# A change to a kernel

A Trainium2 kernel in raw Bass. Each change is traced through the code before it is run; then its result is given, and at the end why.

## The inputs

From the reference program:

~~~python
D_MODEL = 1024
BATCH = 1
SEQ = 2048
DEPTH = 1
D_MIX = D_MODEL
D_ATTN = D_MIX // 2
D_POOL = D_MIX - D_ATTN
HEAD_DIM = 64
N_Q_HEADS = D_ATTN // HEAD_DIM
N_KV_HEADS = 2
Q_PER_KV = N_Q_HEADS // N_KV_HEADS
D_KV = N_KV_HEADS * HEAD_DIM
WINDOW = 128
BLOCK = 128
N_BUCKETS = 32
MAX_DISTANCE = 128
POOL_WINDOWS = (2, 4, 8, 16)
N_POOL_GROUPS = len(POOL_WINDOWS)
POOL_GROUP = D_POOL // N_POOL_GROUPS
D_IN = 2 * D_ATTN + 2 * D_KV + 2 * D_POOL
EPS = 1e-6
NEG = -1e30
D_A = D_MODEL
D_B = D_MODEL
D_MIX_2 = D_A + D_B
N_GROUPS_A = 8
N_HEADS_B = 8
HEAD_DIM_B = D_B // N_HEADS_B
CHUNK = 128
SHORT_CONV = 3
FILTER_EMB = 33
FILTER_HIDDEN = 64
DECAY_TARGET = 1e-2
FAST_DECAY_PCT = 0.3
SLOW_DECAY_PCT = 1.5
D_IN_2 = 4 * D_A + 3 * D_B
_drawn_inputs = setup_inputs
def setup_inputs(seed=0):
    out = dict(first_inputs(seed))
    for name, value in second_inputs(seed + 1).items():
        if name != "x":
            out[name + "_2"] = value
    return out
def setup_inputs(seed=0):
    import zlib
    import numpy as np
    out = dict(_drawn_inputs(seed))
    spreads = {}
    factors = {'attn_sink': 8.0,
     'conv_b_2': 200.0,
     'filt_w1_2': 179.26,
     'filt_b1_2': 200.0,
     'filt_freq1_2': 200.0,
     'filt_w2_2': 168.854,
     'filt_b2_2': 200.0,
     'filt_freq2_2': 200.0,
     'filt_w3_2': 164.152,
     'filt_b3_2': 200.0,
     'filt_freq3_2': 200.0,
     'filt_w_out_2': 157.571,
     'sgu_norm_w_2': 11.095,
     'sgu_norm_b_2': 27.904,
     'sgu_b_2': 5.165,
     'conv_w_2': 2.972,
     'hyena_skip_2': 3.103}
    for name, (base, spread) in spreads.items():
        noise = np.random.default_rng([zlib.crc32(name.encode()), seed]).standard_normal(out[name].shape)
        drawn = base * np.exp(spread * noise) if base else spread * noise
        out[name] = __import__('jax').numpy.asarray(drawn.astype(out[name].dtype))
    for name, factor in factors.items():
        out[name] = (out[name] * factor).astype(out[name].dtype)
    return out
~~~

## The kernel

This version passes the check below. Parts that the changes do not touch are left out, as marked.

~~~python
import math
from contextlib import ExitStack
import concourse.bass as bass
import numpy as np
from concourse import mybir
F32 = mybir.dt.float32
F32R = mybir.dt.float32r
ALU = mybir.AluOpType
ACT = mybir.ActivationFunctionType
AX_X = mybir.AxisListType.X
P = 128
D = 1024
S = 2048
# ... lines 14 to 44 left out
HID = 64
def filter_row(eng, dst, src, rows, r, loaded):
    k, n = (0, 0) if r == 0 else ((r + 2) // 3, (r + 2) % 3)
    for half in range(2):
        row = bass.AP(src.tensor, (n * rows + k) * S + 1024 * half, [[0, HID], [1, 1024]])
        eng.dma_start(dst[HID * half:HID * half + HID], row).then_inc(loaded, 16)
def OPS_OF(rows):
    return 10 * rows - 9
def ROWS_OF(rows):
    return 3 * rows - 2
# ... lines 55 to 63 left out
def filter_op(v, link, W, q, acc, bufs, rows, row_in, row_used, first_rows_in=None):
# ... lines 65 to 67 left out
    def row(r):
# ... lines 69 to 74 left out
        return rows[r % 4]
# ... lines 76 to 104 left out
def first_block(nc, ctx, A, M, WOH, WOL, FH, FL, PS, kept, x1_d, h1_d, h2_d, wv_d):
    def sem(name):
        return ctx.enter_context(nc.semaphore(name))
# ... lines 108 to 111 left out
    def region(base, *dims):
        return region_of(M, base, *dims)
# ... lines 114 to 120 left out
    IDENT = region(48128, P)
# ... lines 122 to 149 left out
    WT = region(36643, HID)
# ... lines 151 to 252 left out
    def first_sync(sp, ahead_of_last, behind_mix, behind_stores):
        xt = A["x"].rearrange("o (i p) d -> p (o i) d", p=P)
        def tokens(c):
            chunk = slice(X_CHUNKS[c], X_CHUNKS[c + 1])
            sp.dma_start(X[:, chunk, :], xt[:, chunk, :]).then_inc(x_in[c], 16)
        tokens(0)
        for dst, name in ((RELT[0:32, :], "c_bucket"), (RELM[0:H, :], "c_relmask"), (RELB[0:32, :], "rel_bias")):
            sp.dma_start(dst, A[name]).then_inc(rel_in, 16)
        sp.dma_start(IDENT, A["c_ident"]).then_inc(norm_in, 16)
# ... lines 262 to 274 left out
        for half in range(2):
            p = slice(HID * half, HID * half + HID)
# ... lines 277 to 339 left out
        for half in range(2):
            p = slice(HID * half, HID * half + HID)
# ... lines 342 to 349 left out
        def rsqrt(dst, src, count, done, n=1):
# ... lines 351 to 365 left out
    def first_scalar(s, ahead_of_scale, ahead_of_square, behind_square):
        def scale_odd(i):
            s.wait_ge(rstd_done, i + 1)
            s.activation(X[:, i], X[:, i], ACT.Copy, scale=RS[:, i:i + 1]).then_inc(x_scaled[1], 1)
# ... lines 370 to 389 left out
        for j, (kind, g, _) in enumerate(turns1):
# ... lines 391 to 403 left out
            if kind == "u":
                if g:
                    s.wait_ge(pool_y, g)
                s.activation(PU[:, PAD:PAD + S], flat, ACT.Copy).then_inc(proj_evac, 1)
# ... lines 408 to 414 left out
            elif kind == "q":
                s.activation(Q[:, g], flat, ACT.Copy, scale=SCALE).then_inc(proj_evac, 1)
            elif kind == "k":
                s.activation(K[:, g], flat, ACT.Copy).then_inc(proj_evac, 1)
            elif kind == "v":
                s.activation(V.rearrange("p a b -> p (a b)"), flat, ACT.Copy).then_inc(proj_evac, 1)
# ... lines 421 to 426 left out
        def weights_high(k):
            s.activation(WOH[:, k], WOL[:, k].bitcast(F32), ACT.Copy).then_inc(woh_done, 1)
        def features_high(i):
# ... lines 430 to 433 left out
            s.activation(FH[:, i % 2, 0:4], GA[:, :, P * i:P * i + P], ACT.Copy).then_inc(fh_done, 1)
            s.activation(FH[:, i % 2, 4:8], FL[:, i % 2, 4:8].bitcast(F32), ACT.Copy).then_inc(fh_done, 1)
        for st, (n, g) in enumerate(STEPS):
            c0, c1 = cols_of(n)
            s.wait_ge(recip_done, st + 1)
            s.activation(SC[:, st % 3, 3, c0:c1], SC[:, st % 3, 3, c0:c1], ACT.Copy,
                         scale=SM[:, st % 3, 4, 3:4]).then_inc(last_prob_done, 1)
            for r in range(4):
# ... lines 442 to 445 left out
                s.activation(turned_keys(st % 2, r, nk), PS[:, 4 + r % 2, 0:nk], ACT.Copy).then_inc(pT_read, 1)
# ... lines 447 to 457 left out
        for i in range(NT):
# ... lines 459 to 475 left out
            s.activation(HS[:, i % 2], X1[:, i % 2], ACT.Copy, scale=RS2[:, i:i + 1]).then_inc(hs_done, 1)
# ... lines 477 to 484 left out
    def first_vector(v, ahead_of_last, behind_features):
# ... lines 486 to 513 left out
        for g, w in enumerate(POOL_WINDOWS):
# ... lines 515 to 531 left out
            for side, at in ((0, 0), (1, S - e)):
                link(v.tensor_tensor(PY[:, at:at + e], src[:, lo + at:lo + at + e], EDGE[:, g, e * side:e * side + e],
                                     ALU.mult))
                ins = v.tensor_tensor(PY[:, at:at + e], PY[:, at:at + e], PU[:, PAD + at:PAD + at + e], ALU.subtract)
                if side == 0:
# ... lines 537 to 644 left out
    def transposes(t, i, first, src, scaled, evac, done):
# ... lines 646 to 651 left out
        for k in range(KD):
            ins = t.transpose(PS[:, first + 2 * (i % 2) + k // 4, P * (k % 4):P * (k % 4) + P],
                              src[:, P * k:P * k + P], IDENT)
        ins.then_inc(done, 1)
    def first_tensor(t, ahead_of_turned):
# ... lines 657 to 729 left out
        def values(st):
# ... lines 731 to 734 left out
            def turned(r):
# ... lines 736 to 739 left out
                for x in range(len(ks)):
                    ins = t.transpose(PS[:, 4 + r % 2, P * x:P * x + P],
                                      SC[:, st % 3, r, c0 + P * x:c0 + P * x + P], IDENT)
# ... lines 743 to 811 left out
def parts_of(x, bits):
# ... lines 813 to 818 left out
    return out + [float(np.float32(x / SCALED))]
# ... lines 820 to 825 left out
def high_low(x):
    h = float(np.float32(x))
    return h, float(np.float32(x - h))
CH = 256
NCH = D // CH
# ... lines 831 to 833 left out
        def sem(name):
            return ctx.enter_context(nc.semaphore(name))
# ... lines 836 to 849 left out
def first_layer(v, link, x, vec, bufs, first, last):
# ... lines 851 to 883 left out
    def sine(x, n, r, rl, z, zl, zh2, zl2, odd, even, a, al, t1, t2, t3, t4):
        ts(n, x, float(np.float32(2 / math.pi)), MAGIC, MUL, ADD)
# ... lines 886 to 978 left out
def second_inputs(nc, A, PS, first, first_ctx, CC, HP, kept, h1_d, h2_d, vn_d, bi_d, u_d, gx_d, yb_d, wv_d):
    with ExitStack() as outer:
        def sem(name):
            return outer.enter_context(nc.semaphore(name))
# ... lines 983 to 997 left out
        def region(base, *dims):
            return region_of(MF, base, *dims)
# ... lines 1000 to 1006 left out
        W2 = region(8192, 3, HID)
        W3 = region(8384, HID)
        WT = region(8448, HID)
# ... lines 1010 to 1026 left out
        at = [0]
        def row_load(eng, r):
            if r >= 4:
                eng.wait_ge(row_used, r - 3)
            filter_row(eng, ROWS[r % 4], h1_d, HID, r, row_in[r % 4])
        def filter_work(v, n):
# ... lines 1033 to 1036 left out
            for _ in range(min(n, OPS_OF(HID) - at[0])):
                filter_op(v, link, W2, at[0], ACC, (TOT, BACK, MISS), ROWS, row_in, row_used)
                at[0] += 1
        def rows_behind(sp, a, n):
            for q in range(a, min(a + n, OPS_OF(HID))):
                r = row_used_by(q)
                if r is not None and r + 4 < ROWS_OF(HID):
                    row_load(sp, r + 4)
            return min(a + n, OPS_OF(HID))
# ... lines 1046 to 1060 left out
        with ExitStack() as ctx:
# ... lines 1062 to 1081 left out
            def values_sync(sp):
# ... lines 1083 to 1101 left out
                def behind_stores():
                    for i in (4, 5, 6, 7):
                        tokens(i)
                    for half in range(2):
                        p = slice(HID * half, HID * half + HID)
# ... lines 1107 to 1160 left out
            def values_scalar(s_, ahead_of_last):
                def values_high(c):
                    q = c % 4
                    high = WVH[:, 2 * q:2 * q + 2].rearrange("p k e -> p (k e)")
                    if c < 4:
                        s_.wait_ge(wv_in[q], 16)
                        s_.activation(high, WVL[:, 2 * q:2 * q + 2].rearrange("p k e -> p (k e)").bitcast(F32), ACT.Copy).then_inc(wh_done, 1)
                    else:
                        s_.wait_ge(wr_in[c % 2], 16 * ((c - 4) // 2 + 1))
                        s_.wait_ge(quarter_done, q + 1)
                        s_.activation(high, WR[:, c % 2], ACT.Copy).then_inc(wh_done, 1)
                def features_high(i):
# ... lines 1173 to 1180 left out
                    s_.activation(HX[:, high_at(i)], raw(i), ACT.Copy).then_inc(high_done, 1)
# ... lines 1182 to 1337 left out
        with ExitStack() as ctx:
# ... lines 1339 to 1374 left out
            def _(sp):
# ... lines 1376 to 1384 left out
                for d in range(2):
                    sp.dma_start(CC[HID * d:HID * d + HID, 0:CH], A["filt_w_out_2"][:, D * d:D * d + CH]).then_inc(kept.first_in, 16)
# ... lines 1387 to 1420 left out
            def _(s):
                def weights_high(w):
                    s.wait_ge(wr_in[w % 2], wr_count(w))
                    s.activation(WH[:, w % 2].rearrange("p k e -> p (k e)"), WR[:, w % 2], ACT.Copy).then_inc(wh_done, 1)
# ... lines 1425 to 1429 left out
                for j, (kind, n, _) in enumerate(tiles):
# ... lines 1431 to 1433 left out
                    if (kind, n) == ("hgate", 7):
                        s.wait_ge(arg3_done, 2)
                        s.activation(L3[2][0:HID], L3[1][0:HID], ACT.Sin).then_inc(sin3_done, 1)
                        s.activation(L3[2][HID:P, 1:S], L3[1][HID:P, S - 1:0:-1], ACT.Sin).then_inc(sin3_done, 1)
# ... lines 1438 to 1444 left out
                    elif kind == "third":
                        s.activation(L3[0], ps, ACT.Copy).then_inc(evac_done, 1)
# ... lines 1447 to 1452 left out
                    elif (kind, n) == LAST_TILE:
                        w = CW[:, 8 * CONV.index(kind) + n]
                        s.wait_ge(gx_stored, 16 * (n + 1))
                        for half in range(2):
                            s.wait_ge(last_half_done, half + 1)
                            part = slice(1024 * half, 1024 * half + 1024)
# ... lines 1459 to 1477 left out
            def _(v):
# ... lines 1479 to 1516 left out
                def third_angle(j):
# ... lines 1518 to 1522 left out
                    v.memset(L3[2][HID:P, 0:1], 0.0).then_inc(arg3_done, 1)
# ... lines 1524 to 1528 left out
                for j, (kind, n, _) in enumerate(tiles):
# ... lines 1530 to 1556 left out
                    if (kind, n) == ("x1", 6):
                        filter_work(v, OPS_OF(HID))
# ... lines 1559 to 1563 left out
            def _(t):
# ... lines 1565 to 1575 left out
                for j, (kind, n, _) in enumerate(tiles):
# ... lines 1577 to 1586 left out
                    elif kind == "third":
                        t.wait_ge(h2_done, 1)
                        for side in range(2):
                            for c in range(NTC):
                                p = slice(HID * (c // 2), HID * (c // 2) + HID)
                                ins = t.matmul(PS[HID * side:HID * side + HID, banks + c, :], W3[p],
                                               MISS[p, TC * (c % 2):TC * (c % 2) + TC], start=True, stop=True)
                    else:
                        w = slot_of[j]
                        t.wait_ge(wl_done, NV + w + 1)
                        for c in range(NTC):
# ... lines 1598 to 1604 left out
                            for k in range(KD):
                                wh, wl = WH[:, w % 2, k], WL[:, w % 2, k]
                                hh, hl = (HX[:, at:at + 4, k] for at in (high_at(4 * c), low_at(4 * c)))
# ... lines 1608 to 1617 left out
def reduce_angle(link, v, x, out, tmp):
    link(v.tensor_scalar(tmp, x, float(np.float32(0.5 / math.pi)), MAGIC, ALU.mult, ALU.add))
    link(v.tensor_scalar(tmp, tmp, MAGIC, None, ALU.subtract))
    for i, part in enumerate(TWO_PI):
        dst = out if i == len(TWO_PI) - 1 else x
        link(v.scalar_tensor_tensor(out=dst, in0=tmp, scalar=-part, in1=x, op0=ALU.mult, op1=ALU.add))
    two_pi = float(np.float32(2 * math.pi))
# ... lines 1625 to 1628 left out
def long_convolution(nc, A, CC, HP, KX, M, PS, kept, L, gx_d, u_d, ya_d, yb_d):
    with ExitStack() as ctx:
        def sem(name):
            return ctx.enter_context(nc.semaphore(name))
        def region(base, *dims):
            return region_of(M, base, *dims)
        STRIP = region(0, 32, P)
        INV = region(4096, 32, P)
        KS = region(8192, 3, 2, 512)
        KB = [region_of(KX, 0, 32 * CH), region(12288, 32 * CH)]
        UIN = region(20480, S)
        DEC = [region(22528 + 512 * i, 512) for i in range(4)]
        KABS = [region(11264 + 512 * i, 512) for i in range(2)]
        KSUM = region(24576, 512)
        WOC = [region_of(CC, 0, CH), region(25088, CH)]
        DELTA = region_of(CC, CH, CH)
        TNEG = region_of(CC, 2 * CH, 32)
        H3 = region_of(HP, 0, S)
        UB = region(25600, 32 * CH)
        GU = region(33792, S)
        UI = region(35840, S)
        GX = region(37888, 2, S // 2)
# ... lines 1651 to 1657 stand in the diff
        ONES = region(41548, 1)
        LAST = 2 * NCH - 1
        GX_LAST = region_of(HP, 0, 2, S // 2)
        YR, WR, GP = late_regions(KX)
        def by_bin(r):
            return r.rearrange("p (a c y) -> p a y c", a=16, y=2)
        def by_channel(r):
# ... lines 1665 to 1672 stand in the diff
            return GX_LAST[:, n % 2] if n // 2 == LAST else GX[:, n % 2]
        def ks_count(n):
            return 4 * n + 4 + n // 16 + 1
        def banks_of(n):
            return 2 * (n % 16 % 3), 2 * (n % 16 % 3) + 1
        def lag_of(cc):
            return 2 if cc == NCH - 1 else 1
        def sample_bank(kq):
            return 6 + kq % 2 if kq < 16 else 7
        const2_in = sem("c3b_in")
        fc_in = sem("fc_in")
        ones_set = sem("ones_set")
        rl_done = sem("rl_done")
        pm_done = sem("pm_done")
        chunk_in = [sem("chunk_in%d" % i) for i in range(2)]
        kgen_done = sem("kgen_done")
        decay_done = sem("decay_done")
        decay_in = [sem("decay_in%d" % i) for i in range(4)]
        k_weighted = sem("k_weighted")
        kabs_done = sem("kabs_done")
        kabs_added = sem("kabs_added")
        l1_done = sem("l1_done")
        l1_read = sem("l1_read")
# ... lines 1696 to 1702 stand in the diff
        kf_done = sem("kf_done")
        uf_done = sem("uf_done")
        ks_done = sem("ks_done")
        y_done = sem("y_done")
        inv_done = sem("inv_done")
        z_done = sem("z_done")
        it_done = sem("it_done")
        ia_done = sem("ia_done")
        yc_done = sem("yc_done")
        gu_in = sem("gu_in")
        gu_last_in = sem("gu_last_in")
        gx_in = [sem("gx_in%d" % i) for i in range(2)]
        gx_last_in = sem("gx_last_in")
        gx_used = sem("gx_used")
        skipped = sem("skipped")
        ya_done = sem("ya_done")
        ya_stored = kept.ya_stored
        block = ctx.enter_context(nc.Block())
        @block.sync
        def _(sp):
            def chunk_constants(cc):
                c0 = CH * cc
                if cc >= 2:
                    sp.wait_ge(k_weighted, 16 * (cc - 1))
                for d in range(2):
                    sp.dma_start(WOC[cc % 2][HID * d:HID * d + HID],
# ... lines 1729 to 1739 stand in the diff
            def gate_half(n):
                ug, half = n // 2, n % 2
                if ug == LAST:
                    sp.wait_ge(kgen_done, 16 * NCH)
                elif n >= 2:
                    sp.wait_ge(gx_used, n - 1)
                sp.dma_start(gate_part(n), gx_d[ug][:, 1024 * half:1024 * half + 1024]).then_inc(gx_last_in if ug == LAST else gx_in[half], 16)
            def gated_out(ug):
                sp.wait_ge(ya_done, ug + 1)
# ... lines 1749 to 1755 stand in the diff
            chunk_constants(1)
            channels_in(1)
            sp.wait_ge(kept.gx_stored, 128)
            for cc in range(NCH):
                gate_in(2 * cc)
                gate_half(4 * cc)
                gate_half(4 * cc + 1)
                if cc + 1 < NCH:
                    if cc + 2 < NCH:
                        chunk_constants(cc + 2)
                    channels_in(2 * cc + 2)
                    channels_in(2 * cc + 3)
                    gate_half(4 * cc + 2)
                    gated_out(2 * cc)
                    gate_in(2 * cc + 1)
                    gate_half(4 * cc + 3)
                    gated_out(2 * cc + 1)
            gate_in(LAST)
            gate_half(2 * LAST)
            gate_half(2 * LAST + 1)
            sp.wait_ge(ia_done, 4 * (LAST - 1))
# ... lines 1777 to 1787 left out
            gated_out(LAST - 1)
            gated_out(LAST)
# ... lines 1790 to 1792 left out
            sp.wait_ge(ya_stored[0], 16 * NCH)
        @block.gpsimd
        def _(g):
            for kq in range(16, 16 * NCH):
# ... lines 1797 to 1799 left out
        def _(s):
            def decays(kq):
                if kq == 0:
                    s.wait_ge(kept.first_in, 64)
                if kq >= 4:
                    s.wait_ge(k_weighted, kq - 3)
                for x in range(2):
                    s.activation(DEC[kq % 4][:, CH * x:CH * x + CH], DELTA, ACT.Exp,
                                 scale=TNEG[:, 2 * kq + x:2 * kq + x + 1]).then_inc(decay_done, 1)
            def absolute(kq):
                cc, j = kq // 16, kq % 16
                s.wait_ge(k_weighted, kq + 1)
                out = KB[cc % 2][:, 512 * j:512 * j + 512]
                if j == 0:
                    if cc:
                        s.wait_ge(l1_done, cc)
                    s.activation(KSUM, out, ACT.Abs).then_inc(kabs_done, 1)
                else:
# ... lines 1818 to 1831 stand in the diff
                else:
                    s.wait_ge(gu_in, 16 * (ug + 1))
                s.activation(gated(ug), gated(ug), ACT.Copy, scale=SKIP[:, ug:ug + 1]).then_inc(skipped, 1)
            def inverse_out(n):
                s.wait_ge(inv_done, n + 1)
                s.activation(UTB[:, n % 16], PS[:, 6, :].rearrange("p (y c) -> p y c", y=2), ACT.Copy).then_inc(z_done, 1)
            decays(0)
            for kq in range(16):
                if kq < 15:
# ... lines 1841 to 1848 stand in the diff
                    bank, ks = banks_of(n)[0], KS[:, p % 3]
                    s.wait_ge(kf_done, n + 1)
                    if n >= 3:
                        s.wait_ge(pm_done, n - 2)
                    for to in range(2):
                        s.activation(ks[HID * to:HID * to + HID, 0], PS[0:HID, bank, :], ACT.Copy).then_inc(ks_done, 1)
                    for to in range(2):
                        s.activation(ks[HID * to:HID * to + HID, 1], PS[HID:P, bank, :], ACT.Copy,
                                     scale=1.0 - 2.0 * to).then_inc(ks_done, 1)
                    if p == 0:
                        s.wait_ge(ks_done, ks_count(n) - 1)
                        s.activation(ks[0:1, 1, 0:CH], PS[HID:HID + 1, bank, 0:CH], ACT.Copy, scale=-1.0).then_inc(ks_done, 1)
                    if p >= lag_of(cc):
                        inverse_out(n - lag_of(cc))
                    if p:
# ... lines 1864 to 1870 stand in the diff
                    inverse_out(16 * cc + 14)
                    weights_high(s, kept, L, 0)
                    weights_high(s, kept, L, 1)
                    inverse_out(16 * cc + 15)
                    s.wait_ge(pm_done, 64)
                    weights_high(s, kept, L, 2)
                    skip(2 * cc)
                    weights_high(s, kept, L, 3)
                    skip(2 * cc + 1)
                    for n in range(4, W_EARLY):
                        weights_high(s, kept, L, n)
                    continue
                absolute(16 * cc + 31)
# ... lines 1884 to 1891 stand in the diff
            v.memset(ONES, 1.0).then_inc(ones_set, 1)
            def weighted(kq):
                cc, j = kq // 16, kq % 16
                v.wait_ge(kgen_done, kq + 1)
                if cc:
                    v.wait_ge(decay_in[kq % 4], 16 * ((kq - 16) // 4 + 1))
                else:
                    v.wait_ge(decay_done, 2 * kq + 2)
                if j == 0 and cc >= 2:
                    v.wait_ge(ia_done, 8 * (cc - 1))
                out = KB[cc % 2][:, 512 * j:512 * j + 512]
                v.tensor_tensor(out.rearrange("p (c x) -> p x c", x=2), PS[:, sample_bank(kq), :].rearrange("p (x c) -> p x c", x=2),
                                DEC[kq % 4].rearrange("p (x c) -> p x c", x=2), ALU.mult).then_inc(k_weighted, 1)
            def summed(kq):
                cc, j = kq // 16, kq % 16
                if j:
                    v.wait_ge(kabs_done, kq + 1)
                    if j > 1:
                        v.wait_ge(kabs_added, 15 * cc + j - 1)
                    v.tensor_tensor(KSUM, KSUM, KABS[j % 2], ALU.add).then_inc(kabs_added, 1)
            def filter_turned(cc, groups):
                for g in groups:
                    n = 16 * cc + g
                    if g == 0:
# ... lines 1916 to 1928 stand in the diff
                cc, ct = ug // 2, ug % 2
                v.wait_ge(z_done, 16 * cc + 16)
                for h in halves:
                    c = P * ct + 64 * h
                    v.transpose(KTC[cc % 2][:, c:c + 64], UTC[:, c:c + 64]).then_inc(it_done, 1)
            def norm(cc):
                v.wait_ge(l1_done, cc + 1)
                for ct in range(2):
                    v.tensor_scalar(RL[:, cc % 2, ct:ct + 1], PS[:, 6 + ct, 0:1], 1e-6, None, ALU.add).then_inc(l1_read, 1)
                v.wait_ge(l1_read, 2 * cc + 2)
                v.reciprocal(RL[:, cc % 2], RL[:, cc % 2]).then_inc(rl_done, 1)
            def gate(ug):
                cc = ug // 2
                v.wait_ge(rl_done, cc + 1)
                v.wait_ge(skipped, ug + 1)
                gu = gated(ug).rearrange("p (m i) -> p i m", i=32)
                for q in range(4):
                    v.wait_ge(ia_done, 4 * ug + q + 1)
                    v.scalar_tensor_tensor(out=gu[:, 8 * q:8 * q + 8], in0=PS[:, 4 + q, :].rearrange("p (i m) -> p i m", m=64),
                                           scalar=RL[:, cc % 2, ug % 2:ug % 2 + 1], in1=gu[:, 8 * q:8 * q + 8],
                                           op0=ALU.mult, op1=ALU.add).then_inc(yc_done, 1)
            def gate_product(ug):
                v.wait_ge(yc_done, 4 * ug + 4)
                for half in range(2):
                    if ug == LAST:
                        v.wait_ge(gx_last_in, 32)
                    else:
                        v.wait_ge(gx_in[half], 16 * (ug + 1))
                    part = gated(ug)[:, 1024 * half:1024 * half + 1024]
                    ins = v.tensor_tensor(part, part, gate_part(2 * ug + half), ALU.mult).then_inc(gx_used, 1)
                v.wait_ge(gx_used, 2 * ug + 2)
                v.sem_inc(ya_done, 1)
            for kq in range(16):
# ... lines 1962 to 1975 stand in the diff
                    u, ks = PS[:, banks_of(n)[1], :], KS[:, p % 3]
                    v.wait_ge(uf_done, n + 1)
                    v.wait_ge(ks_done, ks_count(n))
                    if n:
                        v.wait_ge(y_done, n)
                    v.tensor_tensor(PM[:, 0], u, ks[:, 0], ALU.mult)
                    v.tensor_tensor(PM[0:HID, 1], u[HID:P], ks[0:HID, 1], ALU.mult)
                    v.tensor_tensor(PM[HID:P, 1], u[0:HID], ks[HID:P, 1], ALU.mult).then_inc(pm_done, 1)
                    v.wait_ge(pm_done, n + 1)
                    v.tensor_tensor(UTB[:, p], PM[:, 0].rearrange("p (y c) -> p y c", y=2),
                                    PM[:, 1].rearrange("p (y c) -> p y c", y=2), ALU.subtract).then_inc(y_done, 1)
                    if cc + 1 < NCH:
# ... lines 1988 to 1993 stand in the diff
                    weights_low(v, kept, L, 0)
                    weights_low(v, kept, L, 1)
                    outputs_turned(2 * cc)
                    weights_low(v, kept, L, 2)
                    outputs_turned(2 * cc + 1)
                    weights_low(v, kept, L, 3)
                    gate(2 * cc)
                    gate_product(2 * cc)
                    gate(2 * cc + 1)
                    gate_product(2 * cc + 1)
                    for n in range(4, W_EARLY):
                        weights_low(v, kept, L, n)
                    continue
                if cc + 1 < NCH:
                    filter_turned(cc + 1, range(0, 1))
                    summed(16 * cc + 30)
                    filter_turned(cc + 1, range(1, 2))
                    summed(16 * cc + 31)
                    filter_turned(cc + 1, range(2, 6))
                    outputs_turned(2 * cc, (0,))
                    filter_turned(cc + 1, range(6, 11))
# ... lines 2015 to 2033 stand in the diff
                    if cc:
                        t.wait_ge(chunk_in[cc % 2], 32 * ((cc + 1) // 2))
                    else:
                        t.wait_ge(kept.first_in, 64)
                if kq >= 16:
                    t.wait_ge(k_weighted, kq)
                elif kq >= 2:
                    t.wait_ge(k_weighted, kq - 1)
                if j == 0 and cc >= 2:
                    t.wait_ge(yc_done, 8 * (cc - 1))
                if j == 0 and cc:
                    t.wait_ge(l1_read, 2 * cc)
                for x in range(2):
                    for d in range(2):
                        p = slice(HID * d, HID * d + HID)
                        ins = t.matmul(PS[p, sample_bank(kq), CH * x:CH * x + CH], h3[p, 2 * j + x], WOC[cc % 2][p],
                                       start=True, stop=True)
                ins.then_inc(kgen_done, 1)
            def filter_first(cc):
# ... lines 2053 to 2058 stand in the diff
                        t.wait_ge(kt_done, n - 3)
                    t.matmul(PS[:, n % 4, :], AF, KTC[cc % 2][:, 16 * g:16 * g + 16], start=True, stop=True).then_inc(ak_done, 1)
                ksum = KSUM.rearrange("p (c x) -> p x c", x=2)
                t.wait_ge(kabs_added, 15 * cc + 15)
                if cc:
                    t.wait_ge(z_done, 16 * cc)
                if not cc:
                    t.wait_ge(ones_set, 1)
                for x in range(2):
# ... lines 2068 to 2097 stand in the diff
                if n:
                    t.wait_ge(z_done, n)
                if bp == 0:
                    t.wait_ge(l1_read, n // 8 + 2)
                    if n:
                        t.wait_ge(yc_done, n // 2)
                for x in range(2):
                    ins = t.matmul(PS[:, 6, CH * x:CH * x + CH], INV[:, 2 * bp + x], UTB[:, bp, x],
                                   start=True, stop=True)
                ins.then_inc(inv_done, 1)
            def second_stage(cc):
                t.wait_ge(kt_done, 16 * cc + 16)
                t.wait_ge(ut_done, 8 * cc + 8)
                def forms(p):
                    n = 16 * cc + p
                    if p >= 3:
# ... lines 2114 to 2121 left out
                for p in range(16):
# ... lines 2123 to 2127 left out
                    if cc + 1 < NCH:
                        generate(n + 16)
                for n in range(16 * cc + 16 - lag_of(cc), 16 * cc + 16):
                    inverse(n)
            def inverse_first(ug):
                cc, ct = ug // 2, ug % 2
                t.wait_ge(it_done, 2 * ug + 2)
                t.wait_ge(z_done, 16 * cc + 16)
                t.wait_ge(l1_read, 2 * cc + (4 if cc + 1 < NCH else 2))
                it = KTB[cc % 2]
                for q in range(4):
                    if ct:
                        t.wait_ge(yc_done, 4 * ug - 3 + q)
                    for x in range(8):
                        i = 8 * q + x
                        ins = t.matmul(PS[:, 4 + q, HID * x:HID * x + HID], it[:, i // 2, i % 2, P * ct:P * ct + P], AI,
                                       start=True, stop=True)
# ... lines 2145 to 2156 stand in the diff
                if cc + 1 == NCH:
                    t.wait_ge(pm_done, 64)
                    first_products(t, kept, L, PS, 0)
                    first_products(t, kept, L, PS, 1)
                    inverse_first(2 * cc)
                    first_products(t, kept, L, PS, 2)
                    inverse_first(2 * cc + 1)
                    for n in range(3, W_EARLY - 1):
                        first_products(t, kept, L, PS, n)
# ... lines 2166 to 2179 stand in the diff
W_EARLY = 6
W_AT = ([2048 * n for n in range(10)] + [25600 + 2048 * n for n in range(4)] + [38912, None])
YH_AT, YL_AT = (34816, 36864), (21504, 23552)
class Late:
    def __init__(self, nc, KX):
        at = [(w, w + 1024) if w is not None else (33792, 20480) for w in W_AT]
        self.WH = [placed(nc, "WH_%d" % n, h, [D], F32R) if h else on_top(nc, "WH_%d" % n, [D], F32R) for n, (h, _) in enumerate(at)]
        self.WL = [placed(nc, "WL_%d" % n, l, [D], F32R) for n, (_, l) in enumerate(at)]
        self.YH = [placed(nc, "YH_%d" % i, YH_AT[i], [KY, P], F32R) for i in range(2)]
        self.YL = [placed(nc, "YL_%d" % i, YL_AT[i], [KY, P], F32R) for i in range(2)]
        self.YR, self.WR, self.GP = late_regions(KX)
def place_of(i, k):
    return (k + KD * (i % 2)) % KY
def part_of(i, half):
    return slice(place_of(i, KD * half), place_of(i, KD * half) + KD)
def features_high(s, kept, L, i, half):
    s.wait_ge(kept.y_in[i], 32 - 16 * half)
    part = part_of(i, half)
    s.activation(L.YH[i][:, part], L.YR[:, i, part], ACT.Copy).then_inc(kept.yh_done, 1)
# ... lines 2199 to 2202 left out
def weights_high(s, kept, L, n):
    s.wait_ge(kept.wo_in[n % W_SLOTS], 16 * (n // W_SLOTS + 1))
    s.activation(L.WH[n][:, :], L.WR[:, n % W_SLOTS], ACT.Copy).then_inc(kept.wh_done, 1)
# ... lines 2206 to 2208 left out
def product(t, L, PS, i, n, half):
    at = place_of(i, W_ORDER[n])
    yh, yl = L.YH[i % 2][:, at], L.YL[i % 2][:, at]
    wh, wl = (w[n][:, TC * half:TC * half + TC] for w in (L.WH, L.WL))
    dst = PS[:, 2 * (i % 2) + half, :]
    t.matmul(dst, yh, wh, start=(n == 0), stop=False)
    t.matmul(dst, yl, wh, start=False, stop=False)
    return t.matmul(dst, yh, wl, start=False, stop=(n == KY - 1))
# ... lines 2217 to 2229 left out
def output(nc, A, HP, PS, kept, L, x1_d, ya_d, yb_d, out, o_stored):
    with ExitStack() as ctx:
        def sem(name):
            return ctx.enter_context(nc.semaphore(name))
# ... lines 2234 to 2250 left out
        def _(sp):
# ... lines 2252 to 2254 left out
            for b in range(2):
                sp.wait_ge(kept.ya_stored[b], 16 * NCH)
# ... lines 2257 to 2287 left out
        def _(s):
            def tile_high(i):
                s.wait_ge(y_in[i % 2], 32 * (i // 2 + 1))
                s.wait_ge(mm_done, i - 1)
                s.activation(L.YH[i % 2][:, :], YR[:, i % 2], ACT.Copy).then_inc(yh_done, 1)
# ... lines 2293 to 2346 left out
def build(nc, A, out):
    with ExitStack() as ctx:
        PS = ctx.enter_context(nc.psum_tensor("PS", [P, 8, 512], F32))
        x1_d = scratch(nc, "x1_scratch", (S, D))
        vn_d = scratch(nc, "vn_scratch", (S, D))
        h1_d = scratch(nc, "h1_scratch", (3, HID, S))
# ... lines 2353 to 2373 left out
def t5_buckets():
    rel = np.arange(-255, 256)
    n = np.abs(rel)
    nf = np.maximum(n, 1).astype(np.float32)
    big = 8 + (np.log(nf / np.float32(8)) / np.float32(math.log(16.0)) * np.float32(8)).astype(np.int32)
# ... lines 2379 to 2381 left out
    return onehot.astype(np.float32), np.broadcast_to(mask, (H, REL)).astype(np.float32).copy()
def fft_constants():
# ... lines 2384 to 2386 left out
    c64 = np.zeros((64, 2, 32))
# ... lines 2388 to 2390 left out
    fwd = np.zeros((2, 32, 2, 2, 2, 32))
    for s in range(2):
        fwd[:, :, s, s] = c64.reshape(2, 32, 2, 32)
    inv64 = np.linalg.inv(c64.reshape(64, 64))
    inva = np.zeros((2, 2, 32, 32, 2))
    for s in range(2):
        inva[s, :, :, :, s] = inv64[:, :32].reshape(2, 32, 32)
# ... lines 2398 to 2400 left out
    for bb in range(32):
        re = np.zeros((2, 2, 32, 64))
        im = np.zeros((2, 2, 32, 64))
# ... lines 2404 to 2414 left out
        re, im = re.reshape(128, 64), im.reshape(128, 64)
        strips.append(np.concatenate([re, im], 1))
        inverse.append(np.linalg.inv(np.concatenate([re, im], 1)))
    f = np.float32
    second = np.concatenate([np.stack(strips, 1).reshape(P, -1), np.stack(inverse, 1).reshape(P, -1)], 1)
    return fwd.reshape(P, P).astype(f), inva.reshape(P, 64).astype(f), np.ascontiguousarray(second.astype(f))
def double_sine(x, quarter=0):
# ... lines 2422 to 2428 left out
    return (np.where(n & 1, c, s) * np.where(n & 2, -1, 1)).astype(np.float32)
def position_features():
    f = np.float32
    pos = np.arange(S, dtype=f)
    t = pos * f(1 / (S - 1))
    w = f(2 * math.pi) * pos[:, None] / f(S)
    bands = np.linspace(1e-4, 15, 16).astype(f)[None]
    z = np.concatenate([t[:, None], double_sine(bands * w, 1), -double_sine(bands * w)], axis=1).T
    c = z * f(4097)
    high = c - (c - z)
    return np.ascontiguousarray(np.stack([z, high, z - high])), t
def constants():
    c = {}
    c["c_ident"] = np.eye(P, dtype=np.float32)
    c["c_bucket"], c["c_relmask"] = t5_buckets()
    t = np.arange(S)
    ends = []
    for w in POOL_WINDOWS:
        count = np.minimum(t + w - w // 2, S) - np.maximum(t - w // 2, 0)
        ends.append(np.concatenate([1.0 / count[:PAD // 2], 1.0 / count[-PAD // 2:]]))
# ... lines 2449 to 2458 stand in the diff
    c["c_tneg"] = np.ascontiguousarray(-pos[at].reshape(P, 32))
    lo, hi = math.log(1e-2) / 1.5, math.log(1e-2) / 0.3
    c["c_delta"] = np.abs(np.linspace(lo, hi, D).astype(np.float32))
    later = c["c_delta"].reshape(NCH, 1, 1, 1, CH)[1:]
    c["c_decay"] = np.exp(later * c["c_tneg"].T.reshape(1, 16, 2, P, 1)).transpose(0, 1, 3, 2, 4).reshape(-1, P, 2 * CH).copy()
    return c
def columns(a):
    return np.ascontiguousarray(np.asarray(a).reshape(-1, P).T)
_INS = ["x", "pre_norm_g", "w_in", "rel_bias", "attn_sink", "pool_w", "pool_scale", "w_out", "post_norm_g",
        "pre_norm_w_2", "w_in_2", "conv_w_2", "conv_b_2", "filt_w1_2", "filt_b1_2", "filt_freq1_2", "filt_w2_2",
        "filt_b2_2", "filt_freq2_2", "filt_w3_2", "filt_b3_2", "filt_freq3_2", "filt_w_out_2", "hyena_skip_2",
        "sgu_norm_w_2", "sgu_norm_b_2", "sgu_w_2", "sgu_b_2", "w_out_2", "post_norm_w_2"]
def kernel(**inputs):
    import concourse.bacc as _bacc
    from concourse.bass_utils import run_bass_kernel_spmd as _run
    nc = _bacc.Bacc("TRN2", target_bir_lowering=False, num_devices=1)
# ... lines 2475 to 2479 left out
    arrays["conv"] = np.ascontiguousarray(taps.reshape(24, P, 4).transpose(1, 0, 2).reshape(P, 96))
# ... lines 2481 to 2483 left out
    arrays["sgu_b_2"] = np.ascontiguousarray(inputs["sgu_b_2"].reshape(-1))
# ... lines 2485 to 2492 left out
~~~

## The check

Each version is built for the chip and then run in the instruction-level simulator with its race detector on. The run must end, and the outputs must be finite and agree with the reference within bounds. A version can fail by a data race, a semaphore race, a deadlock, NaN or inf, wrong values, a read of memory that it has not written, or a refusal by the build. The simulator fills memory that was never written with NaN and refuses most reads of bytes that still belong to an earlier tile. The race detector takes semaphore waits and drains, with what follows from them, as order. Queue order serves between TensorE's matmuls and transposes, except in the row-tile case below; on another engine it does not order a compute instruction's write after an earlier compute instruction's read, whatever the distance. It also counts as data races, when nothing orders them, two engines on one PSUM bank and 32-partition quadrant, reads included; two matmuls from different row tiles of one tiling mode into one bank and quadrant; and two Pool instructions in which different Q7 cores both read or both write the same 16 partitions, the cores being counted from each operand's start partition. A wait on an engine's compute instruction covers its earlier compute instructions. Most reads of SBUF or PSUM bytes last written under another tensor's name are refused, padding included.

## Change 1, to the kernel above

~~~diff
--- before.py
+++ after.py
@@ -1651,7 +1651,7 @@
         PM = region(39936, 2, 512)
         IDENT = region(40960, P)
         AF = region(41088, P)
-        AFU = region(41216, 2, P)
+        AFU = region(41216, HID)
         AI = region(41472, HID)
         SKIP = region(41536, KD)
         RL = region(41544, 2, 2)
@@ -1665,8 +1665,8 @@
             return r.rearrange("p (a c y) -> p c a y", a=16, y=2)
         UTB, UTC = by_bin(UB), by_channel(UB)
         KTB, KTC = [by_bin(b) for b in KB], [by_channel(b) for b in KB]
-        UIC = UI.rearrange("p (a c y) -> p c a y", a=8, y=2)
-        UIP = UI.rearrange("p (a c y) -> p a y c", a=8, y=2)
+        UIN_BLOCKS = UIN.rearrange("p (n t) -> p t n", t=64)
+        UI_BLOCKS = UI.rearrange("p (q c i) -> p q i c", c=32, i=16)
         def gated(ug):
             return UIN if ug == LAST else GU
         def gate_part(n):
@@ -1696,7 +1696,6 @@
         ak_done = sem("ak_done")
         kt_done = sem("kt_done")
         uin_in = sem("uin_in")
-        utr_done = sem("utr_done")
         ui_done = sem("ui_done")
         au_done = sem("au_done")
         ut_done = sem("ut_done")
@@ -1729,11 +1728,11 @@
                                  A["filt_w_out_2"][:, D * d + c0:D * d + c0 + CH]).then_inc(chunk_in[cc % 2], 16)
             def channels_in(ug):
                 if ug:
-                    sp.wait_ge(utr_done, 4 * ug)
+                    sp.wait_ge(ui_done, ug)
                 sp.dma_start(UIN, u_d[ug]).then_inc(uin_in, 16)
             def gate_in(ug):
                 if ug == LAST:
-                    sp.wait_ge(utr_done, 4 * LAST + 4)
+                    sp.wait_ge(ui_done, LAST + 1)
                 elif ug:
                     sp.wait_ge(ya_stored[(ug - 1) % 2], 16 * ((ug + 1) // 2))
                 sp.dma_start(gated(ug), u_d[ug]).then_inc(gu_last_in if ug == LAST else gu_in, 16)
@@ -1749,7 +1748,7 @@
                 sp.dma_start(ya_d[ug], gated(ug)).then_inc(ya_stored[ug % 2], 16)
             sp.wait_ge(kept.u_stored, 128)
             channels_in(0)
-            for dst, name in ((AF, "c_fwd"), (AFU.rearrange("p a b -> p (a b)"), "c_fwd_u"), (AI, "c_inv"),
+            for dst, name in ((AF, "c_fwd"), (AFU, "c_fwd_u"), (AI, "c_inv"),
                               (SKIP, "hyena_skip_2"), (IDENT, "c_ident")):
                 sp.dma_start(dst, A[name]).then_inc(const2_in, 16)
             sp.dma_start(M[:, 0:8192], A["c_fft"]).then_inc(fc_in, 16)
@@ -1818,14 +1817,6 @@
                     if 15 * cc + j > 2:
                         s.wait_ge(kabs_added, 15 * cc + max(j - 2, 0))
                     s.activation(KABS[j % 2], out, ACT.Abs).then_inc(kabs_done, 1)
-            def inputs_out(ug):
-                for q in range(4):
-                    n = 4 * ug + q
-                    s.wait_ge(utr_done, n + 1)
-                    if q == 0 and ug:
-                        s.wait_ge(au_done, 8 * ug)
-                    s.activation(UIP[:, 2 * q:2 * q + 2], PS[:, q % 2, :].rearrange("p (a y c) -> p a y c", a=2, y=2),
-                                 ACT.Copy).then_inc(ui_done, 1)
             def skip(ug):
                 if ug == LAST:
                     s.wait_ge(gu_last_in, 16)
@@ -1841,8 +1832,6 @@
                     decays(kq + 1)
                 absolute(kq)
             s.wait_ge(const2_in, 16 * 5)
-            inputs_out(0)
-            inputs_out(1)
             for cc in range(NCH):
                 for p in range(16):
                     n = 16 * cc + p
@@ -1864,7 +1853,7 @@
                         if cc + 1 < NCH:
                             absolute(n + 15)
                         elif p in (12, 13):
-                            s.wait_ge(au_done, 64)
+                            s.wait_ge(au_done, 16)
                             features_high(s, kept, L, p - 12, 1)
                 if cc + 1 == NCH:
                     s.wait_ge(uf_done, 64)
@@ -1884,8 +1873,6 @@
                 for n in range(16 * cc + 16 - lag_of(cc), 16 * cc + 16):
                     inverse_out(n)
                 skip(2 * cc)
-                inputs_out(2 * cc + 2)
-                inputs_out(2 * cc + 3)
                 skip(2 * cc + 1)
         @block.vector
         def _(v):
@@ -1916,13 +1903,17 @@
                         v.wait_ge(kabs_done, 16 * cc + 16)
                     v.wait_ge(ak_done, n + 1)
                     v.transpose(KTC[cc % 2][:, 16 * g:16 * g + 16], PS[:, n % 4, :]).then_inc(kt_done, 1)
-            def inputs_turned(ug):
+            def inputs_split(ug):
+                v.wait_ge(uin_in, 16 * (ug + 1))
+                if ug:
+                    v.wait_ge(au_done, 2 * ug)
+                v.transpose(UI_BLOCKS, UIN_BLOCKS).then_inc(ui_done, 1)
+            def inputs_turned(ug, pair):
                 ct = ug % 2
-                for g in range(4):
-                    n = 4 * ug + g
-                    v.wait_ge(au_done, 2 * n + 2)
-                    if g == 0 and ct == 0 and ug:
-                        v.wait_ge(it_done, 2 * ug)
+                v.wait_ge(au_done, 2 * ug + pair + 1)
+                if ug >= 2:
+                    v.wait_ge(it_done, 2 * ug - 2)
+                for g in (2 * pair, 2 * pair + 1):
                     v.transpose(UTC[:, P * ct + 32 * g:P * ct + 32 * g + 32],
                                 PS[:, 2 * (g % 2):2 * (g % 2) + 2, :].rearrange("p x (c i) -> p c x i", i=16)).then_inc(ut_done, 1)
             def outputs_turned(ug, halves=(0, 1)):
@@ -1962,14 +1953,21 @@
                 weighted(kq)
                 if kq > 1:
                     summed(kq - 2)
+                if kq == 5:
+                    inputs_split(0)
+                elif kq in (8, 11):
+                    inputs_turned(0, kq // 11)
+                if kq == 11:
+                    inputs_split(1)
+                elif kq == 14:
+                    inputs_turned(1, 0)
+            inputs_turned(1, 1)
             filter_turned(0, range(0, 1))
             summed(14)
             filter_turned(0, range(1, 2))
             summed(15)
             filter_turned(0, range(2, 16))
             norm(0)
-            inputs_turned(0)
-            inputs_turned(1)
             for cc in range(NCH):
                 for p in range(16):
                     n = 16 * cc + p
@@ -1988,6 +1986,8 @@
                         weighted(n + 16)
                         if p >= 2:
                             summed(n + 14)
+                        if p == 8:
+                            inputs_split(2 * cc + 2)
                     elif p in (13, 14):
                         features_low(v, kept, L, p - 13, 1)
                 if cc + 1 == NCH:
@@ -2015,19 +2015,21 @@
                     outputs_turned(2 * cc, (1,))
                     filter_turned(cc + 1, range(11, 16))
                     norm(cc + 1)
+                    inputs_turned(2 * cc + 2, 0)
                 outputs_turned(2 * cc + 1)
+                if cc + 1 < NCH:
+                    inputs_turned(2 * cc + 2, 1)
+                    inputs_split(2 * cc + 3)
                 gate(2 * cc)
                 if cc + 1 < NCH:
-                    inputs_turned(2 * cc + 2)
+                    inputs_turned(2 * cc + 3, 0)
+                    inputs_turned(2 * cc + 3, 1)
                 gate_product(2 * cc)
-                if cc + 1 < NCH:
-                    inputs_turned(2 * cc + 3)
                 gate(2 * cc + 1)
                 gate_product(2 * cc + 1)
         @block.tensor
         def _(t):
             h3 = H3.rearrange("p (m i) -> p i m", i=32)
-            u16 = UIN.rearrange("p (k i) -> p i k", i=16)
             def generate(kq):
                 cc, j = kq // 16, kq % 16
                 if j == 0:
@@ -2053,6 +2055,8 @@
                 t.wait_ge(k_weighted, 16 * cc + 16)
                 if cc:
                     t.wait_ge(pm_done, 16 * cc)
+                else:
+                    t.wait_ge(ut_done, 8)
                 for g in range(16):
                     n = 16 * cc + g
                     if g >= 4:
@@ -2068,30 +2072,20 @@
                     for ct in range(2):
                         ins = t.matmul(PS[:, 6 + ct, 0:1], ksum[:, x, P * ct:P * ct + P], ONES, start=(x == 0), stop=(x == 1))
                 ins.then_inc(l1_done, 1)
-            def inputs_turn(ug):
-                t.wait_ge(uin_in, 16 * (ug + 1))
-                if ug % 2 == 0:
+            def inputs_first(ug, pair):
+                t.wait_ge(ui_done, ug + 1)
+                if pair or ug:
+                    t.wait_ge(ut_done, 4 * ug + 2 * pair)
+                if pair == 0 and ug >= 2 and ug % 2 == 0:
                     t.wait_ge(kt_done, 8 * ug + 16)
-                else:
-                    t.wait_ge(ut_done, 4 * ug - 1)
-                for q in range(4):
-                    n = 4 * ug + q
-                    if q >= 2:
-                        t.wait_ge(ui_done, n - 1)
-                    for r in range(4):
-                        ins = t.transpose(PS[:, q % 2, P * r:P * r + P], u16[:, 4 * q + r], IDENT)
-                    ins.then_inc(utr_done, 1)
-            def inputs_first(ug):
-                t.wait_ge(ui_done, 4 * ug + 4)
-                for g in range(4):
-                    n = 4 * ug + g
-                    if g >= 2:
-                        t.wait_ge(ut_done, n - 1)
-                    elif g == 1 and ug % 2:
-                        t.wait_ge(ut_done, 4 * ug)
-                    for x in range(2):
-                        t.matmul(PS[:, 2 * (g % 2) + x, :], AFU[:, x], UIC[:, 32 * g:32 * g + 32],
-                                 start=True, stop=True).then_inc(au_done, 1)
+                for x in range(2):
+                    for g in (2 * pair, 2 * pair + 1):
+                        rows = slice(32 * g, 32 * g + 32)
+                        for side in range(2):
+                            at = 1024 * side + 512 * x
+                            ins = t.matmul(PS[HID * side:HID * side + HID, 2 * (g % 2) + x, :], AFU[rows], UI[rows, at:at + 512],
+                                           start=True, stop=True)
+                ins.then_inc(au_done, 1)
             def inverse(n):
                 bp = n % 16
                 t.wait_ge(y_done, n + 1)
@@ -2145,12 +2139,15 @@
                     ins.then_inc(ia_done, 1)
             for kq in range(16):
                 generate(kq)
-            t.wait_ge(const2_in, 16 * 5)
+                if kq == 8:
+                    t.wait_ge(const2_in, 16 * 5)
+                    inputs_first(0, 0)
+                elif kq == 11:
+                    inputs_first(0, 1)
+                elif kq == 14:
+                    inputs_first(1, 0)
+            inputs_first(1, 1)
             filter_first(0)
-            inputs_turn(0)
-            inputs_first(0)
-            inputs_turn(1)
-            inputs_first(1)
             t.wait_ge(fc_in, 16)
             for cc in range(NCH):
                 second_stage(cc)
@@ -2166,14 +2163,14 @@
                     continue
                 if cc + 1 < NCH:
                     filter_first(cc + 1)
-                    inputs_turn(2 * cc + 2)
+                    inputs_first(2 * cc + 2, 0)
                 inverse_first(2 * cc)
                 if cc + 1 < NCH:
-                    inputs_first(2 * cc + 2)
-                    inputs_turn(2 * cc + 3)
+                    inputs_first(2 * cc + 2, 1)
+                    inputs_first(2 * cc + 3, 0)
                 inverse_first(2 * cc + 1)
                 if cc + 1 < NCH:
-                    inputs_first(2 * cc + 3)
+                    inputs_first(2 * cc + 3, 1)
 KY = 2 * KD
 W_SLOTS = 3
 W_ORDER = list(range(KD, KY)) + list(range(KD))
@@ -2449,10 +2446,7 @@
     c["c_edge"] = np.concatenate(ends).astype(np.float32)
     c["c_feat"], pos = position_features()
     c["c_fwd"], c["c_inv"], c["c_fft"] = fft_constants()
-    c["c_fwd_u"] = np.zeros((P, 2, P), np.float32)
-    for x in range(2):
-        c["c_fwd_u"][x::2, x] = c["c_fwd"][:HID]
-    c["c_fwd_u"] = c["c_fwd_u"].reshape(P, 2 * P)
+    c["c_fwd_u"] = np.tile(c["c_fwd"][0:HID:2, 0:HID], (4, 1))
     d, m, i = np.meshgrid(np.arange(2), np.arange(64), np.arange(32), indexing="ij")
     at = 32 * m + i
     at = np.where(d == 1, (S - at) % S, at)
~~~

### Trace

1. Hunks in order.
- AFU shrinks from [P,2,P] to [P,64]. UIC/UIP give way to UIN_BLOCKS and UI_BLOCKS. `utr_done` goes.
- SP: `channels_in` and `gate_in(LAST)` wait on `ui_done`; the AFU DMA is plain.
- Scalar: `inputs_out` and its calls go; one `au_done` wait changes from 64 to 16.
- Vector: `inputs_split` is new (UIN to UI, `ui_done`). `inputs_turned` takes a pair. Both are placed in the prologue and in the tail, `inputs_split` also at p == 8.
- Tensor: `filter_first(0)` gains a `ut_done` wait. `inputs_turn` goes. `inputs_first` works by pair in banks 0-3 with K=32, M=64.
- Host: `c_fwd_u` is tiled from 32x64.

2. Values, split. `UIN_BLOCKS` is [P,64,32] over token 64n+t. `UI_BLOCKS` is [P,4,16,32], block t = 16q+i, address 512q+16c+i. A 32x32 block transpose gives UI[32g+n, 512q+16c+i] = u[32g+c, 64n+16q+i]. The two shapes differ but hold 2048 elements in 64 blocks each; `v.transpose(KTC[...16 channels], PS[:, n % 4, :])` likewise pairs a four-dim output with a two-dim input.

3. Values, matmul. With q = 2*side+x, output partition 64*side+j, bank 2(g%2)+x, column 16c+i holds the sum over n of AFU[n,j]·u[32g+c, 64n+32side+16x+i]. In the old form, `c_fwd_u[x::2, x] = c_fwd[:HID]` with `u16` put token 16k+i at row k = 4n+2s+x, and `fwd[:, :, s, s]` sent parity s to columns 64s onwards. That is the same sum with side = s. Does `c_fwd[0:HID:2, 0:HID]` pick the right block? Even rows are s=0 for n=0..31, and the first 64 columns are s_out=0, so it is c64's first 32 rows. Layouts match, and `inputs_turned` reads PSUM through the unchanged rearrange. AFU takes 64 columns from 41216, ending at 41280, before AI at 41472.

4. Operands. Is a K=32 matmul at row 96 allowed? The Trainium skill, on TensorE, gives tile positions at 0/32/64/96 matched to operand and output starts. Rows start at 32g and outputs at 0 or 64; N = 512 floats fills one bank. lhsT is [32,64], rhs [32,512], output [64,512]. The split's access patterns have at most three free dims, in SBUF. No printed rule forbids any of it, though a builder-specific limit on start 96 is not visible.

5. Row tiles in one bank. Inside a pair, even g writes banks 0,1 and odd g banks 2,3, so the two row tiles never meet. The two sides share bank and row tile but use quadrants 0-1 and 2-3. Pair 0 to pair 1 has g=0 then g=2 in bank 0: `ut_done, 4 * ug + 2 * pair` is 2 for (0,1), incremented by vector reads that waited on `au_done` 1. For (1,0) it is 4, for (1,1) 6, and for a middle ug=4 it is 16 then 18. `au_done` sits on the last matmul and covers the earlier ones. Each `start=True` clears only its own bank and quadrants, per the PSUM page of the Trainium skill.

6. Other users of banks 0-3. Prologue `generate` uses banks 6 and 7. `filter_first(0)` now follows the inputs and waits `ut_done, 8`, which is all eight reads of ug 0 and 1. `inputs_first(2cc+2, 0)` waits `kt_done` 8*ug+16 = 16cc+32, the last of `filter_turned(cc+1)`. `second_stage` waits `ut_done` 8cc+8 before reusing the banks. `inverse_first` has banks 4-7. No conflict remains here.

7. Prologue progress. Vector at kq=5 runs `inputs_split(0)`, needing `uin_in` 16; SP issues that after `u_stored`. PE after `generate(8)` takes constants and ui_done 1. Vector at kq=8 has `weighted(8)` (generate 8 done), then au_done 1, giving ut_done 2. PE `generate(9)` to `generate(11)` need only weighted(9) at the latest, then (0,1) meets ut_done 2. Vector at kq=11 calls pair 11//11 = 1 with au_done 2, then `inputs_split(1)` needs uin_in 32 and au_done 2. `channels_in(1)` waits ui_done 1, set at kq=5, and `chunk_constants(1)` waits on nothing. PE (1,0) meets ui_done 2 and ut_done 4; vector at kq=14 meets au_done 3. (1,1) meets ut_done 6, and the last turn brings ut_done to 8. No cycle.

8. Main loop progress, cc=1. At p=8 `inputs_split(4)` needs uin_in 80 and au_done 8. SP reaches `channels_in(4)` after `gate_half(4)` and `gate_half(5)`, which need gx_used 3 and 4, made in cc=0; `chunk_constants(3)` needs k_weighted 32, reached in cc=0. `channels_in(5)` waits ui_done 5, set at that p=8. Tail on vector: filter_turned and norm, turn(4,0), outputs_turned(3), turn(4,1), split(5), gate(2), turn(5,0), turn(5,1). PE: filter_first(2), first(4,0), inverse_first(2), first(4,1), first(5,0), inverse_first(3), first(5,1).
- turn(4,1) wants au_done 10. PE first needs inverse_first(2), whose it_done 6 and l1_read 6 come earlier on vector.
- split(5) wants uin_in 96 and au_done 10, both free.
- turn(5,1) wants au_done 12, behind inverse_first(3), which wants yc_done 9..12 from gate(2), already ahead on vector.
The order closes.

9. Last trip. cc=2 splits 6 and 7; ui_done reaches 8 and au_done 16. cc=3 issues no inputs. Scalar's `au_done, 16` is the new total, before YH's second halves overwrite 35840..37888, UI's bytes. `gate_in(LAST)` with `ui_done, LAST + 1` = 8 follows the last read of UIN.

10. UI and UIN hazards. `channels_in(ug)` waits ui_done ug, the read of the earlier UIN. `inputs_split(ug)` waits au_done 2*ug, all matmul reads of the earlier UI. Two uin_in loads are never in flight together. `ui_done` has only vector increments now, and `au_done` only PE's.

11. UTC hazards. The old code waited for both halves of a chunk at ct=0; the new wait is it_done 2*ug-2. Is that enough when turn(4,0) runs before outputs_turned(3)? ug=4 overwrites channels 0-127, last read by outputs_turned(2), which brings it_done to 6 = 2*4-2. outputs_turned(3) reads channels 128-255, interleaved but disjoint bytes. PE reads of UTB and scalar writes of it had ended by `z_done` 16cc+16, waited on in outputs_turned(2). ug=5 waits it_done 8, the end of outputs_turned(3). This weakened wait is exact.

12. Removed waits. `inputs_out` waited for au_done before refilling UI; `inputs_split` carries that. The dropped scalar PSUM reads leave no bank reader behind. Scalar keeps const2_in for SKIP; PE takes const2_in before its first AFU read and hence before AF. Moving the first UI and UB writes earlier keeps them behind `kept.u_stored` through uin_in, and the old chain likewise had no gx_stored wait. Lines 1777-1787 and 2114-2127 are not printed, so any use of the rescaled counts there stays unseen.

13. Weighing. No fault was followed to a failure. The riskiest new access is the early UTC write by `inputs_turned(2cc+2, 0)`, closed by `v.wait_ge(it_done, 2 * ug - 2)`; next is the row-96 matmul, supported by the tile positions the Trainium skill lists. The forecast is a pass, with the remaining doubt on a build restriction for the narrow row tiles.

Verdict before the run: it passes the check (chance of passing: 79 in 100).

### Result

The version passed the check. It also gave the right result on a Trainium2 chip.

## Why change 1 passed

A near version deadlocked:

~~~text
DeadlockException: Deadlock detected!
simulate(): machine quiescent with 13 timeline(s) still parked — deadlock:
  Core 0: ACT is stuck at I-17319 (EventSemaphore, just before kernel.py:2195): au_done (Sem178) is 16 and must be >= 64. Everything found on this core that adds to it has run; PE I-19961 (Matmult, kernel.py:2086) is the last in program order.
  Core 0: SP is stuck at I-16466 (DMACopy, kernel.py:2224): wl_done (Sem120) is 0 and must be >= 1. DVE I-18617 (TensorTensor, kernel.py:2205) would add 1, but comes 17 instructions after I-18590, where DVE is stuck; 15 more instructions would add to it.
[cut]
~~~

From that version to this one:

~~~diff
--- before.py
+++ after.py
@@ -1854,5 +1854,5 @@
                             absolute(n + 15)
                         elif p in (12, 13):
-                            s.wait_ge(au_done, 64)
+                            s.wait_ge(au_done, 16)
                             features_high(s, kept, L, p - 12, 1)
                 if cc + 1 == NCH:
~~~

The easiest place to break was a wait outside the rewritten functions. The old `inputs_first` put `.then_inc(au_done, 1)` on every matmul: 4 groups × 2 = 8 per `ug`, 64 over eight. The new one has a single `ins.then_inc(au_done, 1)` per call: two pairs × eight `ug` = 16. Scalar waits for that total before `features_high(s, kept, L, p - 12, 1)`, and `s.wait_ge(au_done, 16)` matches it.

The near version differs only there, keeping 64. Its message says so: ACT is stuck with `au_done` "16 and must be >= 64", and everything that adds to it has run, the last being PE I-19961. SP waits for a `wl_done` that DVE would add, and DVE is itself stuck at I-18590; likely both follow from ACT, though the printed part does not name DVE's wait.

The wait also states an order that the reuse requires: those two calls write 35840 to 37888, which is `UI`'s region, so all matmul reads of `UI` must have ended. Whether scalar's earlier `s.wait_ge(kf_done, n + 1)` already gives that order is not shown, since the lines that increment `kf_done` are not printed. A threshold below 16 is not run.

The deciding rule, from code and message: a threshold above the sum of all increments is never met.

The trace in hindsight. Step 9 decided it: it recounted "`au_done, 16` is the new total" and tied the wait to `UI`'s bytes under YH, which is where the near version failed. Steps 7, 8 and 11 hold on recount: `ut_done` 2, 4, 6; `au_done` 8, 10, 12; `it_done` 2·4−2 = 6. The pass settles the doubt in steps 4 and 13 about a build limit on the matmul at row 96, and the chip gave the right result with it. Step 12 left "any use of the rescaled counts" in unprinted lines open; the completed run shows no wait there was left unmet.

To carry over. When a change makes a semaphore count fewer increments per round, recount its total and rescale every wait on it, including waits on other engines that guard reuse of the same bytes by a later stage.
